# Plain fp32 score products with q and k stored once, the half of the gate moved into v, and re-timed loads and splits of the output stage

A Trainium2 kernel in Tile, reviewed for correctness before it was run.

## The reference

~~~python
import math
import jax, jax.numpy as jnp
from jax import lax
import numpy as np
D_MODEL = 1024
BATCH = 1
SEQ = 2048
DEPTH = 1
D_INNER = D_MODEL
HEAD_DIM = 64
N_HEADS = D_INNER // HEAD_DIM
N_MIXERS = 2
GRID_W = 64
NA_ROWS = 8
NA_COLS = 16
NA_QBLOCK = 16
NA_KBLOCK = NA_QBLOCK + NA_COLS
DIL_PAIRS = ((128, 1), (512, 4), (2048, 16))
N_DIL_GROUPS = len(DIL_PAIRS)
RMS_EPS = 1e-6
NEG_INF = -1e30
kernel_name = "hybrid_natten_dilated_encoder"
def rmsnorm(x, g):
    xf = x.astype(jnp.float32)
    y = xf * lax.rsqrt(jnp.mean(xf * xf, axis=-1, keepdims=True) + RMS_EPS)
    return (y * g.astype(jnp.float32)).astype(x.dtype)
def alibi_slopes(n_heads):
    return jnp.asarray(2.0 ** (-8.0 * (np.arange(n_heads) + 1) / n_heads), dtype=jnp.float32)
def neighbourhood_attention(q, k, v, rpb):
    B, S, H, hd = q.shape
    rows = S // GRID_W
    kh = min(NA_ROWS, rows)
    kw = NA_COLS
    nb = GRID_W // NA_QBLOCK
    scale = 1.0 / math.sqrt(hd)
    qg = q.reshape(B, rows, GRID_W, H, hd)
    kg = k.reshape(B, rows, GRID_W, H, hd)
    vg = v.reshape(B, rows, GRID_W, H, hd)
    blk = np.arange(nb)
    kb_start = np.clip(blk * NA_QBLOCK - kw // 2, 0, GRID_W - NA_KBLOCK)
    col_idx = kb_start[:, None] + np.arange(NA_KBLOCK)[None, :]
    q_col = blk[:, None] * NA_QBLOCK + np.arange(NA_QBLOCK)[None, :]
    q_cstart = np.clip(q_col - kw // 2, 0, GRID_W - kw)
    kcol = col_idx[:, None, :]
    col_valid = (kcol >= q_cstart[:, :, None]) & (kcol < q_cstart[:, :, None] + kw)
    col_off = np.clip(kcol - q_col[:, :, None] + NA_COLS - 1, 0, 2 * NA_COLS - 2)
    col_bias = rpb.astype(jnp.float32)[:, :, col_off]
    col_valid = jnp.asarray(col_valid)[:, :, None, :]
    def row_fn(r):
        rs = jnp.clip(r - kh // 2, 0, rows - kh)
        qr = lax.dynamic_index_in_dim(qg, r, axis=1, keepdims=False).reshape(B, nb, NA_QBLOCK, H, hd)
        kr = lax.dynamic_slice_in_dim(kg, rs, kh, axis=1)[:, :, col_idx]
        vr = lax.dynamic_slice_in_dim(vg, rs, kh, axis=1)[:, :, col_idx]
        s = jnp.einsum('bnqhd,bknjhd->bhnqkj', qr, kr).astype(jnp.float32) * scale
        row_off = rs + jnp.arange(kh) - r + NA_ROWS - 1
        bias = jnp.take(col_bias, row_off, axis=1).transpose(0, 2, 3, 1, 4)
        s = jnp.where(col_valid[None, None], s + bias[None], NEG_INF)
        p = jax.nn.softmax(s.reshape(B, H, nb, NA_QBLOCK, kh * NA_KBLOCK), axis=-1)
        p = p.reshape(B, H, nb, NA_QBLOCK, kh, NA_KBLOCK).astype(v.dtype)
        o = jnp.einsum('bhnqkj,bknjhd->bnqhd', p, vr)
        return o.reshape(B, GRID_W, H, hd)
    out = lax.map(row_fn, jnp.arange(rows))
    return out.transpose(1, 0, 2, 3, 4).reshape(B, S, H, hd)
def dilated_attention(q, k, v, dil, radius, slopes):
    B, S, H, hd = q.shape
    L = S // dil
    C = radius
    nc = -(-L // C)
    lp = nc * C
    scale = 1.0 / math.sqrt(hd)
    qs = jnp.pad(q.reshape(B, L, dil, H, hd), ((0, 0), (0, lp - L), (0, 0), (0, 0), (0, 0)))
    qc = qs.reshape(B, nc, C, dil, H, hd)
    def band(a):
        a = jnp.pad(a.reshape(B, L, dil, H, hd), ((0, 0), (C, lp - L + C), (0, 0), (0, 0), (0, 0)))
        a = a.reshape(B, nc + 2, C, dil, H, hd)
        return jnp.concatenate([a[:, :-2], a[:, 1:-1], a[:, 2:]], axis=2)
    kc, vc = band(k), band(v)
    s = jnp.einsum('bncrhd,bnjrhd->bhrncj', qc, kc).astype(jnp.float32) * scale
    q_i = np.arange(nc)[:, None] * C + np.arange(C)[None, :]
    k_i = (np.arange(nc)[:, None] - 1) * C + np.arange(3 * C)[None, :]
    delta = k_i[:, None, :] - q_i[:, :, None]
    valid = jnp.asarray((np.abs(delta) <= radius) & (k_i[:, None, :] >= 0) & (k_i[:, None, :] < L))
    dist = jnp.asarray(np.abs(delta) * dil, dtype=jnp.float32)
    bias = -slopes[:, None, None, None] * dist[None]
    s = jnp.where(valid[None, None, None], s + bias[None, :, None], NEG_INF)
    lse = jax.nn.logsumexp(s, axis=-1)
    p = jnp.exp(s - lse[..., None]).astype(v.dtype)
    o = jnp.einsum('bhrncj,bnjrhd->bncrhd', p, vc)
    o = o.reshape(B, lp, dil, H, hd)[:, :L].reshape(B, S, H, hd)
    lse = lse.transpose(0, 3, 4, 2, 1).reshape(B, lp, dil, H)[:, :L].reshape(B, S, H)
    return o, lse
def neighbourhood_mixer(h, w_in, rpb):
    B, S, _ = h.shape
    proj = h @ w_in
    q, k, v, gate = jnp.split(proj, 4, axis=-1)
    heads = lambda a: a.reshape(B, S, N_HEADS, HEAD_DIM)
    o = neighbourhood_attention(heads(q), heads(k), heads(v), rpb)
    return o.reshape(B, S, D_INNER), gate
def dilated_mixer(h, w_in):
    B, S, _ = h.shape
    proj = h @ w_in
    qkv = proj[..., :3 * N_DIL_GROUPS * D_INNER].reshape(B, S, N_DIL_GROUPS, 3, N_HEADS, HEAD_DIM)
    gate = proj[..., 3 * N_DIL_GROUPS * D_INNER:]
    slopes = alibi_slopes(N_HEADS)
    outs, lses = [], []
    for g, (window, dil) in enumerate(DIL_PAIRS):
        o_g, lse_g = dilated_attention(qkv[:, :, g, 0], qkv[:, :, g, 1], qkv[:, :, g, 2],
                                       dil, window // (2 * dil), slopes)
        outs.append(o_g)
        lses.append(lse_g)
    wts = jax.nn.softmax(jnp.stack(lses, axis=0), axis=0)
    o = jnp.einsum('gbsh,gbshd->bshd', wts, jnp.stack(outs, axis=0).astype(jnp.float32))
    return o.astype(h.dtype).reshape(B, S, D_INNER), gate
def setup_inputs(seed: int = 0) -> dict:
    key = jax.random.key(seed)
    ks = jax.random.split(key, 10)
    f32 = jnp.float32
    n_in_a = 4 * D_INNER
    n_in_b = (3 * N_DIL_GROUPS + 1) * D_INNER
    return {
        "x": jax.random.normal(ks[0], (BATCH, SEQ, D_MODEL), f32),
        "norm_0": 1.0 + 0.02 * jax.random.normal(ks[1], (D_MODEL,), f32),
        "w_in_0": jax.random.normal(ks[2], (D_MODEL, n_in_a), f32) * D_MODEL ** -0.5,
        "rpb_0": 0.02 * jax.random.normal(ks[3], (N_HEADS, 2 * NA_ROWS - 1, 2 * NA_COLS - 1), f32),
        "w_out_0": jax.random.normal(ks[4], (D_INNER, D_MODEL), f32) * D_INNER ** -0.5,
        "norm_1": 1.0 + 0.02 * jax.random.normal(ks[5], (D_MODEL,), f32),
        "w_in_1": jax.random.normal(ks[6], (D_MODEL, n_in_b), f32) * D_MODEL ** -0.5,
        "w_out_1": jax.random.normal(ks[7], (D_INNER, D_MODEL), f32) * D_INNER ** -0.5,
        "norm_f": 1.0 + 0.02 * jax.random.normal(ks[8], (D_MODEL,), f32),
    }
def reference(x, norm_0, w_in_0, rpb_0, w_out_0, norm_1, w_in_1, w_out_1, norm_f):
    layers = ((norm_0, w_in_0, rpb_0, w_out_0), (norm_1, w_in_1, None, w_out_1))
    for i in range(DEPTH):
        g, w_in, rpb, w_out = layers[i]
        h = rmsnorm(x, g)
        if i % N_MIXERS == 0:
            o, gate = neighbourhood_mixer(h, w_in, rpb)
        else:
            o, gate = dilated_mixer(h, w_in)
        x = x + (o * jax.nn.silu(gate)) @ w_out
    return rmsnorm(x, norm_f)
_drawn_inputs = setup_inputs
def setup_inputs(seed=0):
    import zlib
    import numpy as np
    out = dict(_drawn_inputs(seed))
    spreads = {}
    factors = {'norm_0': 8.0, 'rpb_0': 24.106, 'norm_f': 8.985}
    for name, (base, spread) in spreads.items():
        noise = np.random.default_rng([zlib.crc32(name.encode()), seed]).standard_normal(out[name].shape)
        drawn = base * np.exp(spread * noise) if base else spread * noise
        out[name] = __import__('jax').numpy.asarray(drawn.astype(out[name].dtype))
    for name, factor in factors.items():
        out[name] = (out[name] * factor).astype(out[name].dtype)
    return out
~~~

## The kernel before

This version passed the check below.

Parts that the change does not touch are left out, as marked.

~~~python
from contextlib import ExitStack
import numpy as np
import concourse.bass as bass
import concourse.tile as tile
from concourse import mybir
from concourse._compat import with_exitstack
from concourse.masks import make_identity
F32 = mybir.dt.float32
F32R = mybir.dt.float32r
BF16 = mybir.dt.bfloat16
I32 = mybir.dt.int32
AF = mybir.ActivationFunctionType
OP = mybir.AluOpType
PSUM = bass.MemoryType.PSUM
DRAM = bass.MemoryType.DRAM
S, D, H, HD = 2048, 1024, 16, 64
ROWS, GW, KH, KW = 32, 64, 8, 16
NK = D // 128
NU = 4 * D // 256
NP = H // 2
RPB_ROWS, RPB_W = 26, 32
EPS = 1e-6
ROOT = (0.703952253, 2.38924456)
ROOT_K = 2 * (2 * ROOT[0]) ** 2
NF_SCALE = -2 * ROOT[0] * 0.375 * ROOT_K ** 2
NEG = -1e30
RES_BUFS, RES_EARLY = 3, 1
KEY_ROWS = [(0, 11), (4, 19), (12, 27), (20, 32)]
KEY_COLS = [(0, 24), (8, 40), (24, 56), (40, 64)]
ROW_TYPE = [0, 1, 1, 2]
COL_TYPE = [0, 1, 1, 2]
TYPE_ROWS = [(0, 11), (-4, 11), (-4, 8)]
TYPE_COLS = [(0, 24), (-8, 24), (-8, 16)]
MASK_N = [[(u1 - u0) * (v1 - v0) for v0, v1 in TYPE_COLS] for u0, u1 in TYPE_ROWS]
MASK_ALL = sum(sum(n) for n in MASK_N[:2])
LAST_ALL = sum(MASK_N[2])
KINDS = {"q": 0, "k": 4, "v": 8, "g": 12}
def mask_table():
    out = []
    for t, (u0, u1) in enumerate(TYPE_ROWS):
        T = (0, 1, 3)[t]
        for c, (v0, v1) in enumerate(TYPE_COLS):
            C = (0, 1, 3)[c]
            half, qr, col, strip, kr, kc = np.ogrid[:2, T * 8:T * 8 + 8, :8, :(v1 - v0) // 8, T * 8 + u0:T * 8 + u1, :8]
            qc = C * 16 + half * 8 + col
            kc = C * 16 + v0 + strip * 8 + kc
            rs = np.clip(qr - KH // 2, 0, ROWS - KH)
            cs = np.clip(qc - KW // 2, 0, GW - KW)
            ok = (kr >= rs) & (kr < rs + KH) & (kc >= cs) & (kc < cs + KW)
            out.append(np.where(ok, 0.0, NEG).astype(np.float32).reshape(128, -1))
    return np.concatenate(out, axis=1)
def strips(C):
    out = []
    for s in range(KEY_COLS[C][0] // 8, KEY_COLS[C][1] // 8):
        halves = [h for h in range(2) if abs(2 * C + h - s) <= 1]
        out.append((s, s - KEY_COLS[C][0] // 8, halves[0] * 64, len(halves) * 64))
    return out
@with_exitstack
def build(ctx, tc, x, xr, xt, wg, rpb, last, w_out, n0, nf, masks, out):
    nc = tc.nc
    ctx.enter_context(tc.manual_schedule())
    dram = ctx.enter_context(tc.tile_pool(name="dram", bufs=1, space=DRAM))
    qd = [dram.tile([128, S], F32, name=f"qd{p}") for p in range(NP)]
    k_hi = [dram.tile([128, S], F32, name=f"k_hi{p}") for p in range(NP)]
    k_lo = [dram.tile([128, S], F32, name=f"k_lo{p}") for p in range(NP)]
    sgd = [dram.tile([128, S], F32, name=f"sgd{p}") for p in range(NP)]
    vd = [dram.tile([4, S, 128], F32, name=f"vd{u}") for u in range(2)]
    ogd = [dram.tile([128, 4, NP, 128], F32, name=f"ogd{T}") for T in range(4)]
    def pool(name, bufs):
        p = ctx.enter_context(tc.tile_pool(name=name, bufs=bufs))
        return lambda shape, dt, nm: p.tile(shape, dt, name=nm, tag=name)
    one = ctx.enter_context(tc.tile_pool(name="one", bufs=1))
    xs = pool("xs", 32)
    wp = pool("wp", 8)
    raw = pool("raw", 6)
    kp = pool("kp", 4)
    qp = pool("qp", 2)
    vp = pool("vp", 2)
    vhalf = []
    def vh(shape, dt, nm):
        if not vhalf:
            t = vp([128, 1024], dt, nm)
            vhalf.extend((t[:, :512], t[:, 512:]))
# ... lines 84 to 93 left out
    lp = pool("lp", 1)
    ev = pool("ev", 8)
    rbp = pool("rbp", 3)
    tiny = ctx.enter_context(tc.tile_pool(name="tiny", bufs=6))
    banks = ctx.enter_context(tc.tile_pool(name="banks", bufs=8, space=PSUM))
    def bank(n, name):
        return banks.tile([128, n], F32, name=name, tag="bank")
    z = ev([128, 512], BF16, "z")
    nc.vector.memset(z, 0.0)
    zp = bank(512, "zp")
    for _ in range(8):
        nc.tensor.matmul(zp, z[:, :128], z, start=True, stop=True)
    ident = one.tile([128, 128], F32, name="ident")
    make_identity(nc, ident)
    ones = one.tile([128, 128], F32, name="ones")
    nc.vector.memset(ones, 1.0)
    onesr = one.tile([128, 128], F32R, name="onesr")
    rt = one.tile([128, 16], F32, name="rt")
    g0 = one.tile([128, NK], F32, name="g0")
    accs = [one.tile([128, 512], F32, name=f"acc{i}") for i in range(2)]
    nc.scalar.dma_start(g0, n0)
    def rsqrt(y, m, n):
        h = tiny.tile([128, 8], I32, name="h")[:, :n]
        a = tiny.tile([128, 8], F32, name="a")[:, :n]
        nc.vector.tensor_scalar(h, m.bitcast(I32), 1, None, op0=OP.arith_shift_right)
        nc.vector.tensor_scalar(y.bitcast(I32), h, -1, 0x5F3759DF, op0=OP.mult, op1=OP.add)
        for _ in range(3):
            nc.vector.tensor_tensor(a, y, y, OP.mult)
            nc.vector.scalar_tensor_tensor(a, a, -0.5, m, op0=OP.mult, op1=OP.mult)
            nc.vector.scalar_tensor_tensor(y, a, 1.5, y, op0=OP.add, op1=OP.mult)
    MK = []
    def load_masks():
        MK.append(mkp([128, MASK_ALL], BF16, "mk"))
        nc.sync.dma_start(MK[0], masks)
    hh, hl = {}, {}
    rb = {}
# ... lines 130 to 141 left out
    def use_item(it):
# ... lines 143 to 163 left out
        else:
            h, l = xs([128, 512], F32R, "woh"), xs([128, 512], F32R, "wol")
            woh[a, b], wol[a, b] = h, l
            nc.scalar.activation(h, t, AF.Copy)
            nc.vector.tensor_tensor(l, t, h.bitcast(F32), OP.subtract)
    rows = {}
    def square(t, half, tile_):
        c = t // 4
        if c not in rows:
            rows[c] = tiny.tile([128, 8], F32, name="ss")
        i = 2 * (t % 4) + half
        nc.scalar.activation(tile_, tile_, AF.Square, accum_out=rows[c][:, i:i + 1])
    def stats(c):
        ss = rows.pop(c)
        m = tiny.tile([128, 8], F32, name="m")[:, :4]
        nc.vector.tensor_tensor(m, ss[:, 0:8:2], ss[:, 1:8:2], OP.add)
        nc.vector.tensor_scalar(m, m, 1.0 / D, EPS, op0=OP.mult, op1=OP.add)
        rsqrt(rt[:, 4 * c:4 * c + 4], m, 4)
    dgs = {}
    def diagonal(c):
        dg = ev([128, 512], F32, "dg")
        for i in range(4):
            nc.vector.tensor_scalar(dg[:, i * 128:(i + 1) * 128], ident, rt[:, 4 * c + i:4 * c + i + 1], None,
                                    op0=OP.mult)
        dgs[c] = h, l = ev([128, 512], F32R, "dgh"), ev([128, 512], F32R, "dgl")
        nc.scalar.activation(h, dg, AF.Copy)
        nc.vector.tensor_tensor(l, dg, h.bitcast(F32), OP.subtract)
    def spread_rstd(c):
        p = bank(512, "prb")
        h, l = dgs.pop(c)
        nc.tensor.matmul(p, onesr, h, start=True, stop=False)
        nc.tensor.matmul(p, onesr, l, start=False, stop=True)
        rb[c] = rbp([128, 512], F32, "rb")
        if c < 2:
            nc.scalar.activation(lay("k", rb[c]), of("k", p), AF.Copy)
        else:
            nc.scalar.activation(rb[c], p, AF.Copy)
# ... lines 201 to 224 left out
    AHEAD = 5
# ... lines 226 to 245 left out
    quiet = [False]
    def consume(n, asked=False, turn=False):
        for _ in range(n):
            load_ahead()
# ... lines 250 to 267 left out
    later = []
    def store(key, lag, f):
        n = len(later)
        while n and later[n - 1][0] > clock[0] + lag:
# ... lines 272 to 277 left out
    written = set()
    def must(*keys):
        assert all(k in written for k in keys), keys
        for n in range(len(later) - 1, -1, -1):
            if later[n][1] in keys:
                for _ in range(n + 1):
                    later.pop(0)[2]()
                break
    def evac(kind, hp, c, p, then):
        tmp = ev([128, 512], F32, "tmp")
        nc.vector.tensor_tensor(lay(kind, tmp), of(kind, p), lay(kind, rb[c]), OP.mult)
        then.append(lambda: give(kind, hp, c, tmp))
    def give(kind, hp, c, t, bank_=False):
        while sum(e[1][0] in "kqg" for e in later) > 1:
            later.pop(0)[2]()
        s = slice(c * 512, c * 512 + 512)
        written.add((kind, hp, c))
        to, at = (lambda o: lay(kind, o), of(kind, t)) if bank_ else (lambda o: o, t)
        if kind == "g":
            sg = ev([128, 512], F32, "sg")
            nc.scalar.activation(to(sg), at, AF.Tanh, scale=0.5)
            nc.vector.scalar_tensor_tensor(to(sg), to(sg), 1.0, at, op0=OP.add, op1=OP.mult)
            store(("g", hp, c), 12, lambda: nc.sync.dma_start(sgd[hp][:, s], sg))
            return
        if kind == "q":
            if bank_:
                t = ev([128, 512], F32, "q")
                nc.scalar.activation(to(t), at, AF.Copy)
            store(("q", hp, c), 12, lambda: nc.sync.dma_start(qd[hp][:, s], t))
            return
        hi = ev([128, 512], F32R, "hi")
        lo = ev([128, 512], F32R, "lo")
        nc.scalar.activation(to(hi), at, AF.Copy)
        nc.vector.tensor_tensor(to(lo), at, to(hi.bitcast(F32)), OP.subtract)
        store(("k", hp, c), 12, lambda: (nc.sync.dma_start(k_hi[hp][:, s], hi.bitcast(F32)),
                                         nc.sync.dma_start(k_lo[hp][:, s], lo.bitcast(F32))))
    def group(w, a, c, n):
        p = bank(512, "pp")
        for k in range(NK):
            if k in (1, 4, 7):
                consume(1)
            b = 2 * a + k // 4
            cols = slice(k % 4 * 128, k % 4 * 128 + 128)
            need(("w", w, b))
            need(("x", k, c))
            nc.tensor.matmul(p, wh[w, b][:, cols], hh[k, c], start=(k == 0), stop=False)
            yield 1
            nc.tensor.matmul(p, wh[w, b][:, cols], hl[k, c], start=False, stop=False)
            yield 1
            nc.tensor.matmul(p, wl[w, b][:, cols], hh[k, c], start=False, stop=(k == NK - 1))
            if k % 4 == 3 and n == last_use["w", w]:
                freed.add((*w, b))
            yield 1
        return p
    def evac_v(u, t, p):
        v = ev([128, 512], F32, "v")
        nc.scalar.activation(v, p, AF.Copy, scale=rt[:, t:t + 1] if t < 8 else 1.0)
        dst = vd[u].rearrange("h n d -> n h d")[t * 128:t * 128 + 128]
        written.add(("v", u, t))
        store(("v", u, t), 8, lambda: nc.sync.dma_start(dst, v.rearrange("p (h d) -> p h d", h=4)))
    order7 = (1, 6, 2, 7, 5, 4, 3)
    uses = {1: ("A11", "B11"), 2: ("A12", "B21"), 3: ("S4", "B22"), 4: ("A22", "T4"),
            5: ("S1", "T1"), 6: ("S2", "T2"), 7: ("S3", "T3")}
    quarter = {"A11": 0, "A12": 1, "A21": 2, "A22": 3}
    def seven_products(us, c0, X1, also):
        seq = [(n, P) for n in range(len(us)) for P in order7]
        last = len(us) - 1
        A, F, B, U = {}, {}, {}, {}
        made = [0]
        def load_w(n, f):
            A[n, f] = raw([128, 512], F32, "raw")
            k, j = us[n]
            b = 512 * quarter[f]
            nc.sync.dma_start(A[n, f], wg[KINDS[k] + j, :, b:b + 512])
        def form(n, P):
            src = A[n, uses[P][0]]
# ... lines 354 to 432 left out
    def gain(f, k):
        r = 4 * (int(f[1]) - 1) + k
        return g0[:, r:r + 1]
    def load_x(c0, f, k, to, cols=slice(0, 512)):
        r, c = int(f[1]) - 1, int(f[2]) - 1 + c0
        nc.sync.dma_start(to[:, cols], xt[(4 * r + k) * 128:(4 * r + k + 1) * 128, c * 512 + cols.start:c * 512 + cols.stop])
    def normed(f, c, k, t):
        nc.vector.scalar_tensor_tensor(t, t, gain(f, k), rb[c], op0=OP.mult, op1=OP.mult)
    def split_to(h, l, t, scale):
        if scale is None:
            nc.scalar.activation(h, t, AF.Copy)
            nc.vector.tensor_tensor(l, t, h.bitcast(F32), OP.subtract)
        else:
            nc.scalar.activation(h, t, AF.Copy, scale=scale)
            nc.vector.scalar_tensor_tensor(l, t, scale, h.bitcast(F32), op0=OP.mult, op1=OP.subtract)
    VR, W = {}, {}
    def load_v0(u, a, b, t=None, cols=slice(0, 512), by=nc.sync):
        key = u, a, b
        if key not in VR:
            VR[key] = t or raw([128, 512], F32, "raw")
        o = 512 * b
        by.dma_start(VR[key][:, cols], wg[KINDS["v"] + 2 * u + a, :, o + cols.start:o + cols.stop])
    def split_v(u, a, b, ks=(0, 1)):
        t = VR[u, a, b].rearrange("p (k c) -> p k c", c=256)
        if a == 0 and ks[0] == 0:
            W[u, b] = wp([128, 2, 512], F32R, "wh"), wp([128, 2, 512], F32R, "wl")
        s, k = slice(a * 256, a * 256 + 256), slice(ks[0], ks[-1] + 1)
        h, l = W[u, b][0][:, k, s], W[u, b][1][:, k, s]
        nc.scalar.activation(h, t[:, k], AF.Copy)
        nc.vector.tensor_tensor(l, t[:, k], h.bitcast(F32), OP.subtract)
        if (a, ks[-1]) == (1, 1):
            for a in range(2):
                del VR[u, a, b]
    ps = {}
    def values_of(X1, u, ts, ks):
        for t in ts:
            if ks[0] == 0:
                ps[t] = bank(512, "pv")
        for k in ks:
            x = X1["B%d%d" % (k // 4 + 1, ts[0] // 4 % 2 + 1)][k % 4]
            h, l = W[u, k // 2][0][:, k % 2], W[u, k // 2][1][:, k % 2]
            for m, (a, b) in enumerate(((x[0], h), (x[0], l), (x[1], h))):
                for t in ts:
                    o = slice(t % 4 * 128, t % 4 * 128 + 128)
                    nc.tensor.matmul(ps[t], a[:, o], b, start=k == 0 and m == 0, stop=k == NK - 1 and m == 2)
                    due(1)
    def place_of(slot_):
# ... lines 480 to 483 left out
    def stage_one():
# ... lines 485 to 493 left out
        slots += sixth[2:] + [(kp, 960)] * 4
        def load(f, k):
            load_x(0, f, k, land[f][k])
        def split(f, t, k, scale=None):
            if f == "T1":
                X1.setdefault(f, []).append((xs([128, 512], F32R, "h"), xs([128, 512], F32R, "l")))
# ... lines 500 to 510 left out
        def also(n, i):
# ... lines 512 to 542 left out
            if n == 0:
# ... lines 544 to 566 left out
                elif i in (4, 5):
                    for k in (0, 1) if i == 4 else (2, 3):
                        split_to(*X2["B21"][k], L2["x21"][k], None)
                    if i == 5:
                        split_v(0, 0, 2)
                        split_v(0, 1, 2)
        norms = {(-2, 3): ("x11", 0), (-2, 5): ("x11", 1), (-1, 0): ("x11", 2), (-1, 1): ("x11", 3),
                 (-1, 3): ("x21", 0), (-1, 4): ("x21", 1), (-1, 5): ("x21", 2), (-1, 6): ("x21", 3)}
        ahead, run = seven_products(us, 0, X1, also)
        parts_ = slice(0, 256), slice(256, 512)
        load_v0(0, 0, 0, cols=parts_[0], by=nc.scalar)
        load_x(0, "x11", 0, land["x11"][0], parts_[0])
        nc.scalar.activation(onesr, ones, AF.Copy)
        load_v0(0, 1, 0, cols=parts_[0])
        load_x(0, "x11", 0, land["x11"][0], parts_[1])
        load_v0(0, 0, 0, cols=parts_[1])
        load_v0(0, 1, 0, cols=parts_[1])
        load("x11", 1)
        for b in (1, 2, 3):
            for a in range(2):
                load_v0(0, a, b, ev([128, 512], F32, "raw") if b == 3 else None)
            for k in (2 * b, 2 * b + 1):
                load("x%d1" % (k // 4 + 1), k % 4)
        for k in range(4):
            load("x12", k)
        halves_of = lambda c: [(4 * c + t, j) for t in range(4) for j in range(2)]
        load_rows(*halves_of(0)[:6])
        for k in range(4):
            load("x22", k)
        for k in range(NK):
            if k == 0:
                for h in range(2):
                    split_to(*(t[:, parts_[h]] for t in X1["B11"][0]), land["x11"][0][:, parts_[h]], gain("x11", 0))
                    if h == 0:
                        split_v(0, 0, 0, (0,))
                        split_v(0, 1, 0, (0,))
                    values_of(X1, 0, (2 * h, 2 * h + 1), (0,))
                continue
            elif k == 1:
                split_v(0, 0, 0, (1,))
                split_v(0, 1, 0, (1,))
            elif k % 2 == 0:
                split_v(0, 0, k // 2)
                split_v(0, 1, k // 2)
            f = "x%d1" % (k // 4 + 1)
            split("B" + f[1:], land[f][k % 4], k % 4, f)
            values_of(X1, 0, (0, 1, 2, 3), (k,))
        for k in range(4):
            split("B12", land["x12"][k], k, "x12")
        square_rows(*halves_of(0)[:6])
        load_rows(*halves_of(0)[6:])
        for a, b in ((0, 0), (1, 0), (0, 1), (1, 1)):
            load_v0(1, a, b)
        values_of(X1, 0, (4, 5), range(4))
        for k in range(4):
# ... lines 622 to 657 left out
        def t4():
            for k in range(4):
                d = land["x21"][k]
                nc.vector.scalar_tensor_tensor(d, d, gain("x21", k), land["x11"][k], op0=OP.mult, op1=OP.subtract)
        def some(f, x, *ks):
            return lambda: [split(f, land[x][k], k) for k in ks]
        def slot(*is_):
            return lambda: [ahead(i, -1) for i in is_]
        def t1(*ks):
            return lambda: [split("T1", land["x12"][k], k, "x11") for k in ks]
        v = lambda t: lambda: evac_v(1, t, ps[t])
# ... lines 669 to 687 left out
    def stage_two():
# ... lines 689 to 693 left out
        slots = {"T2": [(mp, 512)] * 4 + [(kp, 960)] * 4,
                 "T3": [(sp, 512)] * 2 + sixth[:5] + [(lp, 512)],
                 "T4": [(vh, 512)] * 4 + [(mp, 512)] * 2 + [sixth[5], (qp, 512)]}
        def also(n, i):
            if n == 0:
                if i == 0:
                    load_ahead()
                    load_e(0, xp)[0]()
                elif i == 1:
                    load_e(0, xp)[1]()
                    load_masks()
                if i in (1, 2, 3, 4):
                    consume(1)
                if i == 5:
                    consume(2)
                if i in (4, 5):
                    bias(0, 0, i - 4)
                if i == 3:
                    for f in load_k(0, 0) + [load_q(0, 0)]:
                        f()
                if i == 5:
                    split_q(0, 0)
        ahead, run = seven_products(units_two, 2, X2, also)
        def pair(u, ts, *do):
            for b in range(4):
                values_of(X2, u, ts, (2 * b, 2 * b + 1))
                if b < len(do):
                    do[b]()
        def both(*fs):
            return lambda: [f() for f in fs]
        def block(f, x, *ks):
            def g():
                if f not in X2:
                    X2[f] = [(xs([128, 512], F32R, "h"), xs([128, 512], F32R, "l")) for _ in range(4)]
                for k in ks:
                    normed(f, 3, k, x[k])
                    split_to(*X2[f][k], x[k], None)
            return g
        def w(u, b):
# ... lines 733 to 735 left out
        def v(u, *ts):
            return lambda: [evac_v(u, t, ps[t]) for t in ts]
        def t123(*ks):
            def g():
                for k in ks:
# ... lines 741 to 744 left out
            return g
        def t4(*ks):
            def g():
                for k in ks:
                    nc.vector.tensor_tensor(x21[k], x21[k], x11[k], OP.subtract)
            return g
        def form(f, x, *ks):
            def g():
                for k in ks:
# ... lines 754 to 756 left out
            return g
        def t1(*ks):
            def g():
                for k in ks:
# ... lines 761 to 783 left out
    def projections():
        for n, (kind, j, ph, c) in enumerate(halves):
            state["half"] = n
            w = (KINDS[kind] + j, ph)
            for a in range(2):
# ... lines 789 to 800 left out
                state["event"] = clock[0]
                give(kind, 2 * j + a, c, p, True)
            state["done_halves"] = n + 1
    KT, VT, QT, EM, SG, E = {}, {}, {}, {}, {}, {}
    LAST, stored_at = {}, {}
    order = [(p, 0) for p in range(NP)] + [(p, T) for p in range(NP) for T in (1, 2)] + [(p, 3) for p in range(NP)]
    pairs = [(p, T, (h, h + 1)) for p, T in order for h in (0, 2)]
    N = len(pairs)
    lastp = {T: p for p, T in order}
    def slot(T, p):
        return 7 if p == lastp[T] else p - (p > lastp[T])
    def width(C):
        return KEY_COLS[C][1] - KEY_COLS[C][0]
    def load_k(p, T):
        r0, r1 = KEY_ROWS[T]
        n = (r1 - r0) * GW
        must(*[("k", p, c) for c in range(r0 // 8, (r1 + 7) // 8)])
        KT[p, T] = []
        def keys(src):
            t = kp([128, 960], F32R, "kt")
            KT[p, T].append(t.rearrange("p (r c) -> p r c", c=GW))
            nc.sync.dma_start(t[:, :n].bitcast(F32), src[p][:, r0 * GW:r1 * GW])
        return [lambda: keys(k_hi), lambda: keys(k_lo)]
    def load_q(p, T):
        must(("q", p, T))
        def queries():
            QT[p, T] = t = lp([128, 512], F32, "qr")
            nc.sync.dma_start(t, qd[p][:, T * 512:T * 512 + 512])
        return queries
    def split_q(p, T):
        t = QT[p, T]
        QT[p, T] = h, l = qp([128, 512], F32R, "qh"), qp([128, 512], F32R, "ql")
        split_to(h, l, t, HD ** -0.5)
    def load_v(p, T):
        r0, r1 = KEY_ROWS[T]
        must(*[("v", p // 4, t) for t in range(r0 // 2, (r1 + 1) // 2)])
        rows = vd[p // 4][p % 4].rearrange("(k s) d -> k s d", s=8)[8 * r0:8 * r1]
        VT[p, T] = t = vp([128, 1024], F32, "vt").rearrange("p (s d) -> p s d", s=8)
        nc.sync.dma_start(t[:8 * (r1 - r0)], rows)
    def load_sg(p, T):
        must(("g", p, T))
        SG[p, T] = sp([128, 512], F32, "sgt")
        nc.sync.dma_start(SG[p, T], sgd[p][:, T * 512:T * 512 + 512])
    def load_e(p, pool_=None):
        def rows(s):
            t = (pool_ or ep)([128, 512], F32, "e")[:, :480]
            E[p, s] = t.rearrange("p (u v) -> p u v", v=32)
            nc.sync.dma_start(t, rpb[2 * p + s])
        return [lambda: rows(0), lambda: rows(1)]
    def bias(p, ty, cty):
# ... lines 851 to 854 left out
        for s in range(2):
            t = mp([128, 512], F32, "em")[:, :n]
            EM[p, ty, cty, s] = t
            (nc.gpsimd if attending[0] or not s else nc.vector).tensor_tensor(
                sh(t), E[p, s][:, u0 + 4:u1 + 4, v0 + 8:v1 + 8].rearrange("p u (s v) -> p s u v", v=8), sh(MK[0][:, m0:m0 + n]), OP.add)
    def load_last(p):
        if p % 2:
            ts = [mp([128, 512], F32, "em") for _ in range(6)]
# ... lines 863 to 866 left out
        fs = []
        at = 0
        for cty, n in enumerate(MASK_N[2]):
            for s in range(2):
                EM[p, 2, cty, s] = t = ts.pop(0)[:, :n]
                fs.append(lambda t=t, a=at, n=n, s=s: nc.sync.dma_start(t, last[2 * p + s, :, a:a + n]))
            at += n
        return fs
    X, PT, O, ST = {}, {}, {}, {}
    def scores(i, between=None):
        p, T, cs = pairs[i]
        kh, kl = KT[p, T]
        qh, ql = QT[p, T]
        r0, r1 = KEY_ROWS[T]
        got = []
        for C in cs:
            c0, c1 = KEY_COLS[C]
            qs = slice(C * 128, C * 128 + 128)
            pst = [bank((r1 - r0) * (c1 - c0), f"s{s}") for s in range(2)]
            for m, (qq, kk) in enumerate(((qh, kh), (qh, kl), (ql, kh))):
                for s in range(2):
                    a = slice(s * 64, s * 64 + 64)
                    nc.tensor.matmul(pst[s], qq[a, qs], kk[a, :r1 - r0, c0:c1].rearrange("p r (s c) -> p s r c", c=8), start=(m == 0), stop=(m == 2))
            got.append((C, pst))
        ST[i] = st = tiny.tile([128, 12], F32, name="st")
        for j, (C, pst) in enumerate(got):
            n = (r1 - r0) * width(C)
            X[i, C] = [xp([128, 512], F32, f"x{s}")[:, :n] for s in range(2)]
            for s in range(2):
                o = 2 * j + s
                nc.vector.tensor_tensor_reduce(X[i, C][s], pst[s], EM[p, ROW_TYPE[T], COL_TYPE[C], s], -1.0, 1e38,
                                               OP.add, OP.min, st[:, o:o + 1])
            if between and j == 0:
                between()
            for s in range(2):
                o = 2 * j + s
                nc.scalar.activation(X[i, C][s], X[i, C][s], AF.Exp, bias=st[:, o:o + 1], scale=-1.0,
                                     accum_out=st[:, 4 + o:5 + o])
    def normalise(i):
        st = ST.pop(i)
        nc.vector.reciprocal(st[:, 8:12], st[:, 4:8])
        for j, C in enumerate(pairs[i][2]):
            for s in range(2):
                o = 8 + 2 * j + s
                nc.gpsimd.tensor_scalar(X[i, C][s], X[i, C][s], st[:, o:o + 1], 0.5, op0=OP.mult, op1=OP.mult)
    def split(C):
        return [b for b in strips(C) if b[3] == 128], [b for b in strips(C) if b[3] == 64]
    def places(m):
        p, T = order[m]
        put, at = {}, [1024, 1024]
        for C in range(4):
            full, part = split(C)
            for b, blk in enumerate(full):
                for s in range(2):
                    for h in range(2):
                        put[C, blk[0], s, h] = C * 256 + b * 128 + s * 64
            for blk in part:
                for s in range(2):
                    h = blk[2] // 64
                    put[C, blk[0], s, h] = at[h]
                    at[h] += 64
        return put
    def turns(m):
# ... lines 930 to 963 left out
        copy(2)
    def values(i):
        p, T, cs = pairs[i]
        k = 8 * (KEY_ROWS[T][1] - KEY_ROWS[T][0])
# ... lines 968 to 1007 left out
    RES, G, Y = {}, {}, {}
# ... lines 1009 to 1012 left out
    def og_ready(n):
        T = n // 4
        return all(("og", p, T) in written and clock[0] - stored_at[p, T] >= 12 for p in range(NP)
                   if slot(T, p) < parts(n))
    def whole(n):
        return parts(n) == NK or n // 4 in LAST
    def load_og(n):
# ... lines 1020 to 1023 left out
    def load_res(n, j):
        RES[n, j] = rbp([128, 512], F32, "xr")
        nc.sync.dma_start(RES[n, j], x[n * 128:n * 128 + 128, 512 * j:512 * j + 512])
    def split_og(n):
        t = G[n]
        state["event"] = clock[0]
# ... lines 1030 to 1039 left out
    def add_rows(n, j, ps):
        xr = RES.pop((n, j))
        state["event"] = clock[0]
        if j == 0:
            Y[n] = [], tiny.tile([128, 8], F32, name="st3")
# ... lines 1045 to 1068 left out
    def finish(n):
        y, st = Y[n]
        h, r, a = st[:, 2:3], st[:, 3:4], st[:, 4:5]
        def root():
# ... lines 1073 to 1083 left out
            nc.vector.scalar_tensor_tensor(r, a, 5 / ROOT_K ** 2, r, op0=OP.add, op1=OP.mult)
        def scale():
            if n == tiles - 1:
                nc.scalar.activation(y[0], y[0], AF.Copy, scale=r)
                nc.vector.tensor_scalar(y[1], y[1], r, None, op0=OP.mult)
            else:
                for j in range(2):
                    nc.vector.scalar_tensor_tensor(y[j], y[j], r, late["nf"][j], op0=OP.mult, op1=OP.mult)
        def send():
            for j in range(2):
                (nc.scalar if n == tiles - 1 and j == 0 else nc.sync).dma_start(
                    out[n * 128:n * 128 + 128, 512 * j:512 * j + 512], y[j])
        if ended[0]:
            store(("y", n), 12, root)
            store(("y", n), 24, scale)
            store(("y", n), 44, send)
        else:
            roots.append((clock[0] + 8, n, root, scale, send))
    roots = []
    ended = [False]
    def run_roots():
        while roots and (roots[0][0] <= clock[0] or ended[0]):
            _, n, root, scale, send = roots.pop(0)
            root()
            store(("y", n), 9, scale)
            store(("y", n), 27, send)
    turns_ = [(0, 0), (1, 0), (2, 0), (0, 1), (1, 1), (2, 1)] + [(n, j) for n in range(3, tiles) for j in range(2)]
    place = {}
    for k, (n, j) in enumerate(turns_):
        place.setdefault(n, k)
    ready = dict(loaded=2, split=1, res=RES_EARLY)
    def outputs():
        loaded_at = {1: -1e9}
        def more_rows():
            load_res(*turns_[ready["res"]])
            ready["res"] += 1
        def ahead(k, i=0):
            n = ready["loaded"]
            if n < tiles and place[n] <= k + 4 and og_ready(n):
                load_og(n)
                loaded_at[n] = clock[0]
                ready["loaded"] += 1
            if ready["res"] < min(squared[0] + RES_BUFS, k + 3, len(turns_)):
                more_rows()
            n = ready["split"]
            near = 2 if quiet[0] else -1
            if n < ready["loaded"] and place[n] <= k + near and clock[0] - loaded_at[n] >= 28 and whole(n):
                split_og(n)
                ready["split"] += 1
        for k, (n, j) in enumerate(turns_):
            while n >= ready["loaded"]:
                ahead(k)
                if n >= ready["loaded"]:
                    yield None
            while n >= ready["split"]:
                while not whole(ready["split"]):
                    yield None
                split_og(ready["split"])
                ready["split"] += 1
            p = bank(512, "po")
            who = {slot(n // 4, q): q for q in range(NP)}
            for i in range(NK):
                gh, gl = G[n][i]
# ... lines 1147 to 1176 left out
    def feed(n, calm=0):
        credit[0] += n
        while credit[0] > 0 or credit[0] > -calm_debt and clock[0] - state["event"] < calm:
# ... lines 1180 to 1191 left out
            due(got)
    def later_loads(fs, lag, step):
        for k, f in enumerate(fs):
            store(("load",), lag + k * step, f)
    def all_loads():
        while any(e[1][0] == "load" for e in later):
            later.pop(0)[2]()
    def next_sums(m):
        return next((n for n in range(m + 1, cycles) if order[n][1] < 2), None)
    def begin(m):
        all_loads()
        quiet[0] = False
        if m >= 1:
            later_loads([lambda: load_sg(*order[m - 1])], 1, 0)
        if m < cycles:
            later_loads([lambda: load_v(*order[m])], 4, 0)
        if m + 1 < cycles:
            nx = order[m + 1]
            if nx[1] == 3:
                later_loads(load_last(nx[0]), 12, 1.5)
            later_loads(load_k(*nx), 14 if nx[1] < 3 else 22, 5)
        if m == 0:
            bias(0, 0, 2)
            later_loads(load_e(order[1][0]), 5, 3)
    def middle(m):
        if 1 <= m < cycles:
            split_q(*order[m])
        if m + 1 < cycles:
            later_loads([load_q(*order[m + 1])], 1, 0)
    def tables(m):
        p, T = order[m]
        ty = ROW_TYPE[T]
        if (p, ty, 0, 0) not in EM:
            for cty in range(3):
                bias(p, ty, cty)
            quiet[0] = False
    stage_one()
    stage_two()
    attending[0] = True
    for m in range(cycles + 1):
        a = amount[m]
        begin(m)
        feed(a * 0.35)
        if m:
            normalise(2 * m - 1)
        middle(m)
        if m:
            quiet[0] = True
            for k in range(3):
                consume(1 + (m == 1), turn=True)
                feed(a * 0.11)
                if k == 1:
                    run_roots()
            if m < cycles:
                tables(m)
            if quiet[0]:
                consume(1, turn=True)
                feed(a * 0.12)
                quiet[0] = False
            else:
                feed(a * 0.12)
        else:
            feed(a * 0.45)
        feed(a * 0.2, 8)
        if m:
            turns(m - 1)
        if m == cycles:
            all_loads()
            feed(6)
        else:
            scores(2 * m)
            if m == 0:
                for _ in range(2):
                    consume(1, turn=True)
                    feed(first / 2)
            scores(2 * m + 1, lambda: normalise(2 * m))
        if m:
            values(2 * m - 2)
            values(2 * m - 1)
        n = next_sums(m)
        if 0 < m and n and order[m][1] < 2:
            for f in load_e(order[n][0]):
                f()
    ended[0] = quiet[0] = True
    store(("roots",), 8, run_roots)
    while next(outs, 0) != 0:
        due(1)
    due(1e9)
def kernel(**inputs):
    import concourse.bacc as _bacc
# ... lines 1282 to 1315 left out
    args = [nc.dram_tensor(f"in_{n}_dram", a.shape, mybir.dt.from_np(a.dtype), kind="ExternalInput").ap()
            for n, a in arrays.items()]
    args.append(nc.dram_tensor("out_0_dram", (S, D), F32, kind="ExternalOutput").ap())
# ... lines 1319 to 1324 left out
~~~

## The change

The scores are now one fp32 matmul per head instead of three float32r products. Keys therefore go to DRAM once in fp32, and queries go there already scaled by 1/sqrt(64), which removes the per-cycle query split and half the key traffic. The factor 0.5 that belongs to the tanh form of silu moves from the softmax normalisation into the eviction of v, and part of the normalisation moves to ScalarE. First loads are cut finer so that v can start sooner, and the output rows are split in the quiet part of each attention cycle.

~~~diff
--- before.py
+++ after.py
@@ -60,10 +60,9 @@
     nc = tc.nc
     ctx.enter_context(tc.manual_schedule())
     dram = ctx.enter_context(tc.tile_pool(name="dram", bufs=1, space=DRAM))
     qd = [dram.tile([128, S], F32, name=f"qd{p}") for p in range(NP)]
-    k_hi = [dram.tile([128, S], F32, name=f"k_hi{p}") for p in range(NP)]
-    k_lo = [dram.tile([128, S], F32, name=f"k_lo{p}") for p in range(NP)]
+    kd = [dram.tile([128, S], F32, name=f"kd{p}") for p in range(NP)]
     sgd = [dram.tile([128, S], F32, name=f"sgd{p}") for p in range(NP)]
     vd = [dram.tile([4, S, 128], F32, name=f"vd{u}") for u in range(2)]
     ogd = [dram.tile([128, 4, NP, 128], F32, name=f"ogd{T}") for T in range(4)]
     def pool(name, bufs):
@@ -108,8 +107,9 @@
     ones = one.tile([128, 128], F32, name="ones")
     nc.vector.memset(ones, 1.0)
     onesr = one.tile([128, 128], F32R, name="onesr")
     rt = one.tile([128, 16], F32, name="rt")
+    rth = one.tile([128, 8], F32, name="rth")
     g0 = one.tile([128, NK], F32, name="g0")
     accs = [one.tile([128, 512], F32, name=f"acc{i}") for i in range(2)]
     nc.scalar.dma_start(g0, n0)
     def rsqrt(y, m, n):
@@ -178,8 +178,10 @@
         m = tiny.tile([128, 8], F32, name="m")[:, :4]
         nc.vector.tensor_tensor(m, ss[:, 0:8:2], ss[:, 1:8:2], OP.add)
         nc.vector.tensor_scalar(m, m, 1.0 / D, EPS, op0=OP.mult, op1=OP.add)
         rsqrt(rt[:, 4 * c:4 * c + 4], m, 4)
+        if c < 2:
+            nc.vector.tensor_scalar(rth[:, 4 * c:4 * c + 4], rt[:, 4 * c:4 * c + 4], 0.5, None, op0=OP.mult)
     dgs = {}
     def diagonal(c):
         dg = ev([128, 512], F32, "dg")
         for i in range(4):
@@ -298,20 +300,14 @@
             nc.scalar.activation(to(sg), at, AF.Tanh, scale=0.5)
             nc.vector.scalar_tensor_tensor(to(sg), to(sg), 1.0, at, op0=OP.add, op1=OP.mult)
             store(("g", hp, c), 12, lambda: nc.sync.dma_start(sgd[hp][:, s], sg))
             return
-        if kind == "q":
-            if bank_:
-                t = ev([128, 512], F32, "q")
-                nc.scalar.activation(to(t), at, AF.Copy)
-            store(("q", hp, c), 12, lambda: nc.sync.dma_start(qd[hp][:, s], t))
-            return
-        hi = ev([128, 512], F32R, "hi")
-        lo = ev([128, 512], F32R, "lo")
-        nc.scalar.activation(to(hi), at, AF.Copy)
-        nc.vector.tensor_tensor(to(lo), at, to(hi.bitcast(F32)), OP.subtract)
-        store(("k", hp, c), 12, lambda: (nc.sync.dma_start(k_hi[hp][:, s], hi.bitcast(F32)),
-                                         nc.sync.dma_start(k_lo[hp][:, s], lo.bitcast(F32))))
+        if bank_:
+            t = ev([128, 512], F32, kind)
+            nc.scalar.activation(to(t), at, AF.Copy, scale=HD ** -0.5 if kind == "q" else 1.0)
+        elif kind == "q":
+            nc.scalar.activation(t, t, AF.Copy, scale=HD ** -0.5)
+        store((kind, hp, c), 12, lambda: nc.sync.dma_start((qd if kind == "q" else kd)[hp][:, s], t))
     def group(w, a, c, n):
         p = bank(512, "pp")
         for k in range(NK):
             if k in (1, 4, 7):
@@ -330,9 +326,9 @@
             yield 1
         return p
     def evac_v(u, t, p):
         v = ev([128, 512], F32, "v")
-        nc.scalar.activation(v, p, AF.Copy, scale=rt[:, t:t + 1] if t < 8 else 1.0)
+        nc.scalar.activation(v, p, AF.Copy, scale=rth[:, t:t + 1] if t < 8 else 0.5)
         dst = vd[u].rearrange("h n d -> n h d")[t * 128:t * 128 + 128]
         written.add(("v", u, t))
         store(("v", u, t), 8, lambda: nc.sync.dma_start(dst, v.rearrange("p (h d) -> p h d", h=4)))
     order7 = (1, 6, 2, 7, 5, 4, 3)
@@ -451,15 +447,18 @@
         if key not in VR:
             VR[key] = t or raw([128, 512], F32, "raw")
         o = 512 * b
         by.dma_start(VR[key][:, cols], wg[KINDS["v"] + 2 * u + a, :, o + cols.start:o + cols.stop])
-    def split_v(u, a, b, ks=(0, 1)):
+    def split_v(u, a, b, ks=(0, 1), by=None):
         t = VR[u, a, b].rearrange("p (k c) -> p k c", c=256)
         if a == 0 and ks[0] == 0:
             W[u, b] = wp([128, 2, 512], F32R, "wh"), wp([128, 2, 512], F32R, "wl")
         s, k = slice(a * 256, a * 256 + 256), slice(ks[0], ks[-1] + 1)
         h, l = W[u, b][0][:, k, s], W[u, b][1][:, k, s]
-        nc.scalar.activation(h, t[:, k], AF.Copy)
+        if by is None:
+            nc.scalar.activation(h, t[:, k], AF.Copy)
+        else:
+            by.tensor_copy(h, t[:, k])
         nc.vector.tensor_tensor(l, t[:, k], h.bitcast(F32), OP.subtract)
         if (a, ks[-1]) == (1, 1):
             for a in range(2):
                 del VR[u, a, b]
@@ -582,12 +581,15 @@
         load_v0(0, 0, 0, cols=parts_[1])
         load_v0(0, 1, 0, cols=parts_[1])
         load("x11", 1)
         for b in (1, 2, 3):
-            for a in range(2):
-                load_v0(0, a, b, ev([128, 512], F32, "raw") if b == 3 else None)
-            for k in (2 * b, 2 * b + 1):
-                load("x%d1" % (k // 4 + 1), k % 4)
+            for j in range(2):
+                for a in range(2):
+                    if b == 1:
+                        load_v0(0, a, b, cols=parts_[j])
+                    elif j == 0:
+                        load_v0(0, a, b, ev([128, 512], F32, "raw") if b == 3 else None)
+                load("x%d1" % (b // 2 + 1), (2 * b + j) % 4)
         for k in range(4):
             load("x12", k)
         halves_of = lambda c: [(4 * c + t, j) for t in range(4) for j in range(2)]
         load_rows(*halves_of(0)[:6])
@@ -598,9 +600,9 @@
                 for h in range(2):
                     split_to(*(t[:, parts_[h]] for t in X1["B11"][0]), land["x11"][0][:, parts_[h]], gain("x11", 0))
                     if h == 0:
                         split_v(0, 0, 0, (0,))
-                        split_v(0, 1, 0, (0,))
+                        split_v(0, 1, 0, (0,), nc.vector)
                     values_of(X1, 0, (2 * h, 2 * h + 1), (0,))
                 continue
             elif k == 1:
                 split_v(0, 0, 0, (1,))
@@ -708,12 +710,10 @@
                     consume(2)
                 if i in (4, 5):
                     bias(0, 0, i - 4)
                 if i == 3:
-                    for f in load_k(0, 0) + [load_q(0, 0)]:
-                        f()
-                if i == 5:
-                    split_q(0, 0)
+                    load_k(0, 0)()
+                    load_q(0, 0)()
         ahead, run = seven_products(units_two, 2, X2, also)
         def pair(u, ts, *do):
             for b in range(4):
                 values_of(X2, u, ts, (2 * b, 2 * b + 1))
@@ -814,24 +814,19 @@
     def load_k(p, T):
         r0, r1 = KEY_ROWS[T]
         n = (r1 - r0) * GW
         must(*[("k", p, c) for c in range(r0 // 8, (r1 + 7) // 8)])
-        KT[p, T] = []
-        def keys(src):
-            t = kp([128, 960], F32R, "kt")
-            KT[p, T].append(t.rearrange("p (r c) -> p r c", c=GW))
-            nc.sync.dma_start(t[:, :n].bitcast(F32), src[p][:, r0 * GW:r1 * GW])
-        return [lambda: keys(k_hi), lambda: keys(k_lo)]
+        def keys():
+            t = kp([128, 960], F32, "kt")
+            KT[p, T] = t.rearrange("p (r c) -> p r c", c=GW)
+            nc.sync.dma_start(t[:, :n], kd[p][:, r0 * GW:r1 * GW])
+        return keys
     def load_q(p, T):
         must(("q", p, T))
         def queries():
-            QT[p, T] = t = lp([128, 512], F32, "qr")
-            nc.sync.dma_start(t, qd[p][:, T * 512:T * 512 + 512])
+            QT[p, T] = qp([128, 512], F32, "q")
+            nc.sync.dma_start(QT[p, T], qd[p][:, T * 512:T * 512 + 512])
         return queries
-    def split_q(p, T):
-        t = QT[p, T]
-        QT[p, T] = h, l = qp([128, 512], F32R, "qh"), qp([128, 512], F32R, "ql")
-        split_to(h, l, t, HD ** -0.5)
     def load_v(p, T):
         r0, r1 = KEY_ROWS[T]
         must(*[("v", p // 4, t) for t in range(r0 // 2, (r1 + 1) // 2)])
         rows = vd[p // 4][p % 4].rearrange("(k s) d -> k s d", s=8)[8 * r0:8 * r1]
@@ -874,20 +869,18 @@
         return fs
     X, PT, O, ST = {}, {}, {}, {}
     def scores(i, between=None):
         p, T, cs = pairs[i]
-        kh, kl = KT[p, T]
-        qh, ql = QT[p, T]
+        kt, qt = KT[p, T], QT[p, T]
         r0, r1 = KEY_ROWS[T]
         got = []
         for C in cs:
             c0, c1 = KEY_COLS[C]
             qs = slice(C * 128, C * 128 + 128)
             pst = [bank((r1 - r0) * (c1 - c0), f"s{s}") for s in range(2)]
-            for m, (qq, kk) in enumerate(((qh, kh), (qh, kl), (ql, kh))):
-                for s in range(2):
-                    a = slice(s * 64, s * 64 + 64)
-                    nc.tensor.matmul(pst[s], qq[a, qs], kk[a, :r1 - r0, c0:c1].rearrange("p r (s c) -> p s r c", c=8), start=(m == 0), stop=(m == 2))
+            for s in range(2):
+                a = slice(s * 64, s * 64 + 64)
+                nc.tensor.matmul(pst[s], qt[a, qs], kt[a, :r1 - r0, c0:c1].rearrange("p r (s c) -> p s r c", c=8), start=True, stop=True)
             got.append((C, pst))
         ST[i] = st = tiny.tile([128, 12], F32, name="st")
         for j, (C, pst) in enumerate(got):
             n = (r1 - r0) * width(C)
@@ -901,15 +894,18 @@
             for s in range(2):
                 o = 2 * j + s
                 nc.scalar.activation(X[i, C][s], X[i, C][s], AF.Exp, bias=st[:, o:o + 1], scale=-1.0,
                                      accum_out=st[:, 4 + o:5 + o])
-    def normalise(i):
+    def normalise(i, both=False):
         st = ST.pop(i)
         nc.vector.reciprocal(st[:, 8:12], st[:, 4:8])
         for j, C in enumerate(pairs[i][2]):
             for s in range(2):
                 o = 8 + 2 * j + s
-                nc.gpsimd.tensor_scalar(X[i, C][s], X[i, C][s], st[:, o:o + 1], 0.5, op0=OP.mult, op1=OP.mult)
+                if both and j:
+                    nc.scalar.activation(X[i, C][s], X[i, C][s], AF.Copy, scale=st[:, o:o + 1])
+                else:
+                    nc.gpsimd.tensor_scalar(X[i, C][s], X[i, C][s], st[:, o:o + 1], None, op0=OP.mult)
     def split(C):
         return [b for b in strips(C) if b[3] == 128], [b for b in strips(C) if b[3] == 64]
     def places(m):
         p, T = order[m]
@@ -1099,8 +1095,9 @@
             store(("y", n), 44, send)
         else:
             roots.append((clock[0] + 8, n, root, scale, send))
     roots = []
+    runs = [0]
     ended = [False]
     def run_roots():
         while roots and (roots[0][0] <= clock[0] or ended[0]):
             _, n, root, scale, send = roots.pop(0)
@@ -1111,24 +1108,33 @@
     place = {}
     for k, (n, j) in enumerate(turns_):
         place.setdefault(n, k)
     ready = dict(loaded=2, split=1, res=RES_EARLY)
+    def now():
+        return clock[0] + 26 * runs[0]
+    def split_rows():
+        n = ready["split"]
+        if n < ready["loaded"] and "turn" in ready and place[n] <= ready["turn"] + 3 and now() - late["loaded_at"][n] >= 40 and whole(n) \
+                and sum(1 if hasattr(g, "rearrange") else 2 for g in G.values()) <= 6:
+            split_og(n)
+            ready["split"] += 1
+            return True
     def outputs():
-        loaded_at = {1: -1e9}
+        loaded_at = late["loaded_at"] = {0: -1e9, 1: -1e9}
         def more_rows():
             load_res(*turns_[ready["res"]])
             ready["res"] += 1
         def ahead(k, i=0):
             n = ready["loaded"]
             if n < tiles and place[n] <= k + 4 and og_ready(n):
                 load_og(n)
-                loaded_at[n] = clock[0]
+                loaded_at[n] = now()
                 ready["loaded"] += 1
             if ready["res"] < min(squared[0] + RES_BUFS, k + 3, len(turns_)):
                 more_rows()
             n = ready["split"]
-            near = 2 if quiet[0] else -1
-            if n < ready["loaded"] and place[n] <= k + near and clock[0] - loaded_at[n] >= 28 and whole(n):
+            ready["turn"] = k
+            if ended[0] and n < ready["loaded"] and place[n] <= k + 2 and clock[0] - loaded_at[n] >= 28 and whole(n):
                 split_og(n)
                 ready["split"] += 1
         for k, (n, j) in enumerate(turns_):
             while n >= ready["loaded"]:
@@ -1206,19 +1212,14 @@
         if m < cycles:
             later_loads([lambda: load_v(*order[m])], 4, 0)
         if m + 1 < cycles:
             nx = order[m + 1]
+            later_loads([load_q(*nx), load_k(*nx)], 7, 5)
             if nx[1] == 3:
-                later_loads(load_last(nx[0]), 12, 1.5)
-            later_loads(load_k(*nx), 14 if nx[1] < 3 else 22, 5)
+                later_loads(load_last(nx[0]), 15, 1.5)
         if m == 0:
             bias(0, 0, 2)
             later_loads(load_e(order[1][0]), 5, 3)
-    def middle(m):
-        if 1 <= m < cycles:
-            split_q(*order[m])
-        if m + 1 < cycles:
-            later_loads([load_q(*order[m + 1])], 1, 0)
     def tables(m):
         p, T = order[m]
         ty = ROW_TYPE[T]
         if (p, ty, 0, 0) not in EM:
@@ -1232,21 +1233,22 @@
         a = amount[m]
         begin(m)
         feed(a * 0.35)
         if m:
-            normalise(2 * m - 1)
-        middle(m)
+            normalise(2 * m - 1, True)
         if m:
             quiet[0] = True
             for k in range(3):
-                consume(1 + (m == 1), turn=True)
+                if not split_rows():
+                    consume(1 + (m == 1), turn=True)
                 feed(a * 0.11)
                 if k == 1:
                     run_roots()
             if m < cycles:
                 tables(m)
             if quiet[0]:
-                consume(1, turn=True)
+                if not split_rows():
+                    consume(1, turn=True)
                 feed(a * 0.12)
                 quiet[0] = False
             else:
                 feed(a * 0.12)
@@ -1267,8 +1269,9 @@
             scores(2 * m + 1, lambda: normalise(2 * m))
         if m:
             values(2 * m - 2)
             values(2 * m - 1)
+        runs[0] += 1
         n = next_sums(m)
         if 0 < m and n and order[m][1] < 2:
             for f in load_e(order[n][0]):
                 f()
~~~

## The check

The check is the build for the chip, then a run in the instruction-level simulator with its race detector on. The run must end, and the outputs must be finite and agree with the reference within bounds. The ways it can end:

A. it passes
B. a data race: two accesses to the same memory (SBUF, PSUM or DRAM) that nothing orders, a PSUM bank conflict among them
C. a semaphore race: a wait that different increments can meet, or an increment or clear that is not ordered with a wait and can change what the wait sees
D. deadlock or hang: instructions wait on each other for ever, whether the build finds the cycle, the simulator stops, or the run times out
E. NaN or inf turns up in an output or on the way
F. wrong values: finite, but they differ from the reference by more than the check allows
G. a read of memory that was never written or still holds another tile's data, or an access out of bounds
H. the build refuses the kernel: no space, an operand or instruction that the hardware rules do not allow, or a check of the builder such as low-precision accumulation
I. the chip stops the program with an error

## The review, before the run

**Slots with early loads (deadlock risk).** `load_q` now takes `qp`, which has two slots, where it used to take `lp`.
- In stage two, T4 lists one `(qp, 512)`, so the load at `i == 3` finds the second slot. The exception would be a `qp` entry in `sixth`, whose definition is not shown.
- In the loop, `begin(m)` queues `load_q(*nx)`. At that point only QT[m] is live, because QT[m-1] was last read by `scores` in cycle m-1. That makes two tiles for two slots.
- `kp` now holds one tile per cycle in four slots.
- `ev` gets lighter. Each non-bank k took tmp, hi and lo, and now takes one tile. `give` still flushes until at most one older k, q or g store is pending.

**Tile kept until its store.** A non-bank k now stores `t` itself instead of copies. The old q branch did the same with the same kind of tile, and the visible producer `evac` makes a fresh `tmp`. The in-place `nc.scalar.activation(t, t, AF.Copy, scale=HD ** -0.5)` comes before the store in program order. It is safe unless the unseen part of `seven_products` reads a finished output again.

**Build assertion.** `load_q(*nx)` calls `must(("q", p, T))` at `begin(m)`, where it used to be called after `feed(a * 0.35)`.
- Queries of T 0 and 1 appear to come from stage one.
- `(p, 2)` and `(p, 3)` may come from `projections`.
- The k assertion already stood at `begin(m)`, so q is wanted 35% of a cycle earlier than before. `amount` is hidden, so this cannot be fully closed.

**Output splits.** `split_rows` runs while the `outs` generator is suspended.
- It splits only a loaded, whole tile, and advances `ready["split"]`.
- The generator reads `G[n][i]` only for its current tile, which is already split.
- Interference in `while not whole(ready["split"])` would need LAST to appear just before a `split_rows` call. A `feed` runs first in each cycle, and T = 3 becomes whole only after the last such call.
- The guard `<= 6` allows a peak of eight slots (six live plus two new). At turn 3, tiles 0 to 2 hold six and tile 3 one, so it refuses. At turn 4, tiles 1, 2, 3 and 4 hold 2+2+1+1 = 6 and the peak is eight. The pool size is not checked here, but the guard fits eight.
- `clock[0] - loaded_at[n]` mixes clocks once `ended` is set, because `loaded_at` carries `26 * runs[0]`. That only delays the early split; the generator's own `split_og` still runs.

**Scores.** `pst[0]` and `pst[1]` are separate banks, each written by one matmul with `start=True, stop=True`. At most 480 columns are written (15 × 32), within one bank as the Trainium skill's "PSUM — Partial Sum Buffer" requires. The operands start at partitions 0 and 64, as before. Both are F32, so no mixed dtype arises.

**Numerics.**
- `sg` holds 2·silu. The 0.5 left `normalise` in both branches and entered `evac_v` as `rth` for t < 8 and 0.5 otherwise, so it is applied once.
- `rth` is written in `stats(c)` for c < 2 right after `rt`, which covers columns 0 to 7.
- 1/8 is applied once to q in both the bank and tile paths, and `split_q` is gone. Both factors are powers of two.
- The Copy with a `[P,1]` scale has a precedent in `evac_v`, and "ScalarE: Activation LUTs" in the Trainium skill allows it.

**Load order.** For b = 1, 2, 3 the new indices give x11[2,3], x21[0,1] and x21[2,3], the same set as before. For b = 1 both halves of both v tiles are loaded before `split_v` reads them. `raw` still holds six.

**`split_v` on VectorE.** `by.tensor_copy(h, t[:, k])` writes F32R, a dtype VectorE already writes for `l`, and the subtraction follows on the same data. The shapes agree at [128, 1, 256].

**Uninitialised reads.** `kt` is read only for `:r1 - r0` rows, which are exactly the ones loaded. `kd` is covered by `must`.

**Space.** `rth` adds 32 bytes per partition to the pool `one`, and no other pool grows.

**Least trust:** the earlier `must` on q, and the slot count behind `split_rows`.

Chances: A 79%, B 2%, C 1%, D 6%, E 1%, F 4%, G 2%, H 5%, I 0%.

Forecast: A.

## The result

The version passed the check.

## An earlier try

An earlier version of this change deadlocked:

~~~text
DeadlockException: Deadlock detected!
Tile gl_8941 (needed by I-8943, InstTensorTensor from kernel.py::1030) is waiting for a slot of tag 'wp' of pool 'wp' (bufs=8); all of that tag's slots are held by gh_8290, gh_8502, gh_8513, gh_8940, gl_8291, gl_8503, gl_8514, ograw_8741.
Tile s0_9057 (needed by I-9059, InstMatmult from kernel.py::882) is waiting for a slot of tag 'bank' of pool 'banks' (bufs=8); all of that tag's slots are held by ph1_8981, ph1_8983, ph1_9009, po_8922, s0_9036, s0_9040, s1_9037, s1_9041.
If the tiles on a line above must be live at the same time, raise bufs= for their tag or give some of them another tag.
  line 1321, in kernel: with tile.TileContext(nc) as tc:
~~~

From that version to this one:

~~~diff
--- before.py
+++ after.py
@@ -1107,19 +1107,20 @@
     turns_ = [(0, 0), (1, 0), (2, 0), (0, 1), (1, 1), (2, 1)] + [(n, j) for n in range(3, tiles) for j in range(2)]
     place = {}
     for k, (n, j) in enumerate(turns_):
         place.setdefault(n, k)
     ready = dict(loaded=2, split=1, res=RES_EARLY)
     def now():
         return clock[0] + 26 * runs[0]
     def split_rows():
         n = ready["split"]
-        if n < ready["loaded"] and "turn" in ready and place[n] <= ready["turn"] + 3 and now() - late["loaded_at"][n] >= 40 and whole(n):
+        if n < ready["loaded"] and "turn" in ready and place[n] <= ready["turn"] + 3 and now() - late["loaded_at"][n] >= 40 and whole(n) \
+                and sum(1 if hasattr(g, "rearrange") else 2 for g in G.values()) <= 6:
             split_og(n)
             ready["split"] += 1
             return True
     def outputs():
         loaded_at = late["loaded_at"] = {0: -1e9, 1: -1e9}
         def more_rows():
             load_res(*turns_[ready["res"]])
             ready["res"] += 1
         def ahead(k, i=0):
~~~

## Why

**Splitting output rows between score cycles.** This is where the change can stop the build, and the earlier try decides it. That version lacked the last condition of `split_rows` and deadlocked on tag `wp`, for which the kernel has `wp = pool("wp", 8)`.

- The holders were three finished pairs (gh_8290/gl_8291, gh_8502/gl_8503, gh_8513/gl_8514), ograw_8741 and the new gh_8940. That is 6 + 1 + 1 = 8.
- The waiter is gl_8941, written by I-8943. It directly follows gh_8940 in code order and would be the ninth tile.
- The three pairs and the raw tile come before the waiter. The raw tile is most likely the input of that same subtraction, so it cannot go first. The pairs most likely wait for output matmuls that come later.
- The second line, I-9059 waiting for a bank, stands later in the code. It is most likely a consequence: `scores` evicts its banks with `nc.vector.tensor_tensor_reduce`, and those evictions queue behind I-8943 if it too runs on VectorE, which the printed code does not show. The first blockage would then reach TensorE and the matmuls that would free the pairs. The message does not print this chain.

The new version adds `sum(1 if hasattr(g, "rearrange") else 2 for g in G.values()) <= 6`. A split takes two slots while its raw tile is still held, so six held tiles give a peak of eight.

The schedule explains why seven could be held. `turns_` starts `(0, 0), (1, 0), (2, 0), (0, 1), (1, 1), (2, 1)`, so three tiles stay split at once. `place[3]` is 6, and `place[n] <= ready["turn"] + 3` admits tile 3 from turn 3, when three pairs and one raw tile make 7. The guard now refuses, and the caller falls through to `consume`. A bound of 7 would allow the earlier state again (not run).

**Split against generator.** Both advance `ready["split"]`, but all of this is build-time Python, and the generator is suspended while `split_rows` runs. The test `"turn" in ready` stands before `ready["turn"]` and `late["loaded_at"]` are used. It matters because `loaded=2, split=1` makes `n < ready["loaded"]` true before the generator has first run. Without it the lookup would raise an error at that point (not run).

**Query and key slots.** `load_q` takes one `qp` tile per cycle, and `scores` reads it directly. While tile m+1 loads, only tile m is live, which fits two slots. Keys take one of four `kp` slots per cycle instead of two. The earlier `must(("q", p, T))` is a build assertion, and the finished build shows that it holds.

**Factors.** The 0.5 is in neither branch of the new `normalise` and entered `evac_v` once, as `rth` for `t < 8` and 0.5 otherwise. `rth` covers eight columns and is filled in `stats(c)` for c < 2. Keeping 0.5 in the GpSimd branch alone would halve part of the attention output (not run). The 1/8 is applied to q once in each path of `give`, and `split_q` is gone. Both factors are powers of two.

**Scores.** Each head has its own bank and one matmul with `start=True, stop=True`, at most 15 × 32 = 480 fp32 columns. There is no accumulation group to break, and the operand starts (partitions 0 and 64) are unchanged.

**Not settled.** Whether the peak of eight is reached in the passing run is not shown, nor how close the outputs came to the bounds. No run isolates the `qp` move, the finer loads or the VectorE copy in `split_v`.

## On a chip

The pass gives no time on a chip, so whether one fp32 product per head beats three float32r products is open; nothing shown measures it. "ScalarE: Activation LUTs" in the Trainium skill reports measured `exp` errors of up to 165 ULP, and nothing shown says whether the simulator models them.

## The review in hindsight

The forecast was right. The deciding step was the slot count for `split_rows`: at turn 3, "tiles 0 to 2 hold six and tile 3 one, so it refuses", and at turn 4 six held tiles plus two new ones make eight. The deadlock of the earlier try has the state that the review found the guard to refuse: three pairs, one raw tile, then a gh and a gl that needs a ninth slot.

One real weakness is that the size of eight was inferred from the guard ("the guard fits eight") and not confirmed separately. `wp = pool("wp", 8)` is in the kernel, and the deadlock message now ties the tiles to that pool.

The earlier `must` on q was rightly left as a doubt, and the finished build closes it.

## What to carry to other kernels

When a step that turns one tile into two of the same tag, and reads the source for both, is moved earlier, count the slots at its peak: the source stays held until the second result is written, so the step needs two free slots, not one. If the step is optional at that point, guard it with a count of live tiles, and test the bound at the moment when most tiles are in flight. In a deadlock report with several waiting tiles, start with the earliest in code order, since later ones may only be consequences.
